# A change to a kernel

A Trainium2 kernel in raw Bass. Each change is traced through the code before it is run; then its result is given, and at the end why.

## The inputs

From the reference program:

~~~python
D_MODEL = 1024
BATCH = 1
SEQ = 256
DEPTH = 2
GRID_W = 64
CTX_LEN = 256
EPS = 1e-6
NEG_INF = -1e30
NA_HEADS = 8
NA_HEAD_DIM = 64
NA_WIDTH = NA_HEADS * NA_HEAD_DIM
NA_KH = 8
NA_KW = 16
SGU_GROUPS = 8
SGU_WIDTH = D_MODEL - NA_WIDTH
SGU_GROUP_DIM = SGU_WIDTH // SGU_GROUPS
SGU_CHUNK = 128
HYB_IN = 3 * NA_WIDTH + 2 * SGU_WIDTH
RET_HEADS = 8
RET_QK_DIM = D_MODEL // RET_HEADS
RET_V_DIM = 2 * RET_QK_DIM
RET_QK_WIDTH = RET_HEADS * RET_QK_DIM
RET_V_WIDTH = RET_HEADS * RET_V_DIM
RET_CHUNK = 128
RET_IN = 2 * RET_QK_WIDTH + 2 * RET_V_WIDTH
ROPE_BASE = 10000.0
D_FF = 2816
CONV_W = 3
N_EVEN = (DEPTH + 1) // 2
N_ODD = DEPTH // 2
N_META = 16
A_HEADS = 4
A_WIDTH = D_MODEL
A_HEAD_DIM = A_WIDTH // A_HEADS
A_CHUNK = 64
B_WIDTH = D_MODEL
B_BLOCKS = 8
B_BLOCK_DIM = B_WIDTH // B_BLOCKS
B_CONV = 4
LRU_C = 8.0
C_HEADS = D_MODEL // 128
C_QK_DIM = D_MODEL // (2 * C_HEADS)
C_V_DIM = 2 * C_QK_DIM
ROT_DIM = C_QK_DIM // 4
ROPE_THETA = 500000.0
Q_BLOCK = 128
def setup_inputs(seed=0):
    out = dict(first_inputs(seed))
    for name, value in second_inputs(seed + 1).items():
        if name != "x":
            out[name + "_2"] = value
    return out
def setup_inputs(seed=0):
    import zlib
    import numpy as np
    out = dict(_drawn_inputs(seed))
    spreads = {}
    factors = {'na_rpb': 21.572,
     'ffn_conv_b': 3.295,
     'lru_conv_b_2': 3.748,
     'lru_b_r_2': 64.0,
     'lru_b_i_2': 63.764,
     'c_lambda_2': 8.0,
     'c_subln_2': 3.688}
    for name, (base, spread) in spreads.items():
        noise = np.random.default_rng([zlib.crc32(name.encode()), seed]).standard_normal(out[name].shape)
        drawn = base * np.exp(spread * noise) if base else spread * noise
        out[name] = __import__('jax').numpy.asarray(drawn.astype(out[name].dtype))
    for name, factor in factors.items():
        out[name] = (out[name] * factor).astype(out[name].dtype)
    return out
~~~

## The kernel

This version passes the check below. Parts that the changes do not touch are left out, as marked.

~~~python
from contextlib import ExitStack
import math
import numpy as np
import concourse.bass as bass
from concourse import mybir
F32 = mybir.dt.float32
F32R = mybir.dt.float32r
ALU = mybir.AluOpType
ACT = mybir.ActivationFunctionType
AX = mybir.AxisListType
P = 128
D = 1024
DC = D // P
# ... lines 14 to 28 left out
    at, n = {}, 0
# ... lines 30 to 35 left out
        at[name] = n
# ... lines 37 to 44 left out
        self.cut = self.half * self.width // K
# ... lines 46 to 65 left out
def _number(projections):
    slot, tile, freed, before = 0, 0, {"act": 0, "dve": 0}, None
    for p in projections:
        p.slot0, p.tile0, p.freed0 = slot, tile, freed[p.freed_by]
        p.handover = (before, freed[before]) if before not in (None, p.freed_by) else None
        slot, tile = slot + p.n, tile + p.n * p.tiles
        freed[p.freed_by] += p.n
        before = p.freed_by
        p.last = False
# ... lines 75 to 90 left out
def each_slot(eng, p, body, peel=False, after=None):
    if after:
        for s in range(p.n):
            body(Step(p, None, s))
            after(s)
        return
    first = min(2, p.n) if p.peel or peel else 0
    pairs = (p.n - 1 - first) // 2
    if pairs < 2:
        pairs = 0
    for s in range(first):
        body(Step(p, None, s))
    if pairs:
        with eng.Fori(0, pairs) as i:
            for b in range(2):
                body(Step(p, i, first + b))
    for s in range(first + 2 * pairs, p.n):
        body(Step(p, None, s))
def stack_kernel(nc, t, out, layers):
    proj = _number(layers)
    ctx = ExitStack()
    with ctx:
        base = 16512
        def at(name, shape, offset, dt=F32):
            assert offset + 4 * int(np.prod(shape[1:])) <= 229344 - base, name
            return nc.alloc_sbuf_tensor_at(name, shape, dt, offset=base + offset)
        KB = 1024
# ... lines 118 to 121 left out
        HB = 4352 * 4
        h0 = 64 * KB
        c0 = h0 + 2 * HB
        at_const = [c0]
        def const(name, shape):
            t = at(name, shape, at_const[0])
            at_const[0] += (4 * int(np.prod(shape[1:])) + 31) // 32 * 32
            return t
        vec = const("vec", [P, NVEC])
        ident = const("ident", [P, P])
        ones = const("ones", [P, P])
        flip = const("flip", [P, P])
        swap_ret = const("swap_ret", [P, P])
        swap_c = const("swap_c", [P, P])
        head_sel = const("head_sel", [P, 4, P])
        one_row = const("one_row", [P, T2])
# ... lines 138 to 144 stand in the diff
        A = at_const[0]
        H_hi = {T1: at("Hhi512", [P, DC, T1], h0, F32R), SEQ: at("Hhi256", [P, 16, SEQ], h0, F32R),
                T2: at("Hhi272", [P, 16, T2], h0, F32R)}
        H_lo = {T1: at("Hlo512", [P, DC, T1], h0 + HB, F32R), SEQ: at("Hlo256", [P, 16, SEQ], h0 + HB, F32R),
                T2: at("Hlo272", [P, 16, T2], h0 + HB, F32R)}
# ... lines 150 to 153 left out
        root = at("root", [P, T1], nt0 + 6 * KB)
        rstd = at("rstd", [P, T1], nt0 + 8 * KB)
        nt = at("nt", [P, 2, T1], nt0 + 10 * KB)
# ... lines 157 to 163 stand in the diff
                T2: at("Flo272", [P, MLH, T2], A + 38 * KB, F32R)}
        cgu = at("cgu", [P, 2, 2, T1], A + 60 * KB)
        sg = at("sg", [P, 2, T1], A + 68 * KB)
# ... lines 167 to 169 left out
        u_sb = at("u_sb", [P, 4, T1], A + 8 * KB)
        v_sb = at("v_sb", [P, 4, 512], A + 16 * KB)
        k_sb = at("k_sb", [P, 4, T1], A + 24 * KB)
        q_sb = at("q_sb", [P, 4, T1], A + 32 * KB)
# ... lines 174 to 204 left out
        m0, m1 = h0 + 8 * 4 * T2, h0 + HB + 8 * 4 * T2
# ... lines 206 to 222 left out
        wk = ctx.enter_context(nc.psum_tensor("wk", [P, 4, 512], F32))
        acc = ctx.enter_context(nc.psum_tensor("acc", [P, 4, 512], F32))
        sems = {}
        def sem(name):
            sems[name] = ctx.enter_context(nc.semaphore(name))
            return sems[name]
# ... lines 229 to 244 left out
        def stream_weights(sp):
            for p in layers:
                src = t["w_" + p.name]
                def load(slot, r, value):
                    if value is not None:
                        sp.wait_ge(lo_done, 2 * value)
                    sp.dma_start(w_raw[:, r, 0:p.width], slot).then_inc(w_loaded[r], 16)
# ... lines 252 to 261 left out
        def split_hi(act, st):
# ... lines 263 to 269 left out
            for a, b in ((0, q.cut), (q.cut, q.width)):
                act.activation(w_hi[:, r, a:b], w_raw[:, r, a:b], ACT.Copy).then_inc(hi_done, 1)
# ... lines 272 to 280 left out
        def split_first(eng):
            q = layers[0]
            for i, (a, b) in enumerate(((0, q.cut), (q.cut, q.width))):
                if eng is nc.scalar:
                    eng.wait_ge(w_loaded[0], 16)
                    eng.activation(w_hi[:, 0, a:b], w_raw[:, 0, a:b], ACT.Copy).then_inc(hi_done, 1)
                else:
                    eng.wait_ge(hi_done, i + 1)
                    eng.tensor_tensor(w_lo[:, 0, a:b], w_raw[:, 0, a:b], w_hi[:, 0, a:b].bitcast(F32),
                                      ALU.subtract).then_inc(lo_done, 1)
        def project(pe, name, x_hi, x_lo, need=None, after=None):
# ... lines 292 to 294 left out
            def slot(st):
# ... lines 296 to 299 left out
                first = need is not None and st.i is None and st.b == 0
# ... lines 301 to 335 left out
        def load_biases(pool):
            rows = t["na_rpb"].tensor
            for s in range(2):
                for h in range(8):
                    src = bass.AP(rows, h * 465 + (5 - s) * 31 + 15 - 63, [[1, GRID_W], [31, 6], [1, GRID_W]])
# ... lines 341 to 346 left out
        def V(name, i=0, n=1):
            return vec[:, VEC[name] + i:VEC[name] + i + n]
        def Vd(name, i):
# ... lines 350 to 361 stand in the diff
                pool.dma_start(ada_ring[:, r, :], t["w_ada"][ADA_FIRST + r]).then_inc(ada_ring_loaded[r], 16)
# ... lines 363 to 443 stand in the diff
                for j in parts:
                    part, one = [(1, 1.0), (2, 0.0), (4, 1.0), (5, 0.0)][j]
                    ins = dve.scalar_tensor_tensor(gains[:, layer, j, s, :], mod[:, layer, 8 * part:8 * part + 8, s], one,
# ... lines 447 to 456 stand in the diff
        def ada_gain(layer, j):
            return lambda s, c: gains[:, layer, j, s, c:c + 1]
        def ada_shift(layer, part):
            return lambda s, c: mod[:, layer, 8 * part + c, s:s + 1]
        NORMS = [(T1, 0, BOTH, ada_gain(0, 0), ada_shift(0, 0)), (T1, 0, BOTH, ada_gain(0, 2), ada_shift(0, 3)),
                 (T1, 0, BOTH, ada_gain(1, 0), ada_shift(1, 0)), (SEQ, LAT, ONLY, ada_gain(1, 2), ada_shift(1, 3))]
        for name, i in [("norm_mix", 0), ("norm_mlp", 0), ("norm_mix", 8), ("norm_mlp", 8), ("norm_final", 0)]:
            NORMS.append((T2, X2, [(0, 0, T2)], lambda s, c, name=name, i=i: V(name, i + c), None))
# ... lines 465 to 471 left out
        def x_ready_for(eng, j, c):
# ... lines 473 to 476 left out
            else:
                p = proj[("ab_out1", "mlp0_out1", "c_out", "mlp1_out1")[j - 5]]
# ... lines 479 to 489 left out
        def act_norm(act, j, meanwhile=None):
            n, x0, groups, gain, shift = NORMS[j]
            if j == 0:
                act.wait_ge(s_vec, 16)
            for c in range(DC):
                x_ready_for(act, j, c)
                if c >= 2:
                    act.wait_ge(nsq_used, DC * j + c - 1)
                act.activation(sq[:, c % 2, 0:n], X[:, c, x0:x0 + n], ACT.Square).then_inc(nsq_ready, 1)
            act.wait_ge(nsq_used, DC * (j + 1))
            act.activation(root[:, 0:n], wk[:, 0, 0:n], ACT.Sqrt, bias=V("eps"), scale=1.0 / D).then_inc(root_ready, 1)
            if meanwhile:
                meanwhile()
            if j < 3:
                act.wait_ge(s_gain, j + 1)
            for c in range(DC):
                act.wait_ge(nt_ready, DC * j + c + 1)
                if c >= 2 and j != FINAL:
                    act.wait_ge(h_ready, DC * j + c - 1)
                if c >= 2 and j == FINAL:
                    act.wait_ge(s_out[c % 2], 16 * (c // 2))
                for i, (s, a, b) in enumerate(groups):
                    kw = {} if shift is None else {"bias": shift(s, c)}
                    ins = act.activation(n32[:, c % 2, a:b], nt[:, c % 2, a:b], ACT.Identity, scale=gain(s, c), **kw)
                ins.then_inc(n32_ready, 1)
                if j == FINAL:
                    continue
                act.wait_ge(n32_ready, DC * j + c + 1)
                act.activation(H_hi[n][:, c, 0:n], n32[:, c % 2, 0:n], ACT.Copy).then_inc(hhi_ready, 1)
        def dve_norm(dve, j, meanwhile=None):
            n, x0, groups, gain, shift = NORMS[j]
            dve.wait_ge(root_ready, j + 1)
            dve.reciprocal(rstd[:, 0:n], root[:, 0:n]).then_inc(rstd_ready, 1)
            if meanwhile:
                meanwhile()
            dve.wait_ge(rstd_ready, j + 1)
            def lo(c):
                dve.wait_ge(hhi_ready, DC * j + c + 1)
                dve.tensor_tensor(H_lo[n][:, c, 0:n], n32[:, c % 2, 0:n], H_hi[n][:, c, 0:n].bitcast(F32),
                                  ALU.subtract).then_inc(h_ready, 1)
            for c in range(DC):
                if c >= 2:
                    dve.wait_ge(n32_ready, DC * j + c - 1)
                dve.tensor_tensor(nt[:, c % 2, 0:n], X[:, c, x0:x0 + n], rstd[:, 0:n], ALU.mult).then_inc(nt_ready, 1)
                if c >= 1 and j != FINAL:
                    lo(c - 1)
            if j != FINAL:
                lo(DC - 1)
# ... lines 538 to 543 left out
        def dve_y(dve, name, add=None):
            p = proj[name]
            n = p.T
            def slot(st):
                split_lo(dve, st)
                for c in range(p.C):
# ... lines 550 to 552 left out
                    if add:
                        dve.wait_ge(freed["dve"], proj[add].freed0 + st.s + 1)
# ... lines 555 to 581 left out
        def pe_residual(pe, r):
            n = RES[r][0]
            pe.wait_ge(ysq_used, DC * (r + 1))
            pe.matmul(wk[:, 1, 0:n], ones[:, :], sq_acc[:, 0:n], start=True, stop=True).then_inc(ysum_ready, 1)
        def act_residual(act, r):
            n = RES[r][0]
            act.wait_ge(ysum_ready, r + 1)
            act.activation(root[:, 0:n], wk[:, 1, 0:n], ACT.Sqrt, bias=V("eps"), scale=1.0 / D).then_inc(yroot_ready, 1)
# ... lines 590 to 612 left out
        def act_ffn_in(act, layer, half):
            p = proj[ffn_name(layer, half, "in")]
            n, f0 = p.T, (2 * layer + half) * FFH
            def slot(st):
                split_hi(act, st)
                f, r = st.s + f0, st.parity()
                for c in range(2):
# ... lines 620 to 623 left out
                    act.activation(cgu[:, r, c, 0:n], acc_tile(p, r, c), ACT.Identity,
                                   bias=Vd("conv_b", m + layer * 44), scale=Vd("conv_w", m + (layer * 3 + 1) * 44))\
                        .then_inc(conv_mid, 1)
                act.wait_ge(conv_gate, f + 1)
                act.activation(sg[:, r, 0:n], cgu[:, r, 0, 0:n], ACT.Silu).then_inc(silu_done, 1)
            each_slot(act, p, slot)
        def dve_ffn_in(dve, layer, half):
# ... lines 631 to 634 left out
            def slot(st):
# ... lines 636 to 650 left out
        def pool_hidden(pool, p, f0, left, right, ready):
            n = p.T
            def slot(st):
# ... lines 654 to 676 left out
        def act_gelu(act, name, dst, func=ACT.Gelu_apprx_tanh, after=None):
            p = proj[name]
            def slot(st):
                split_hi(act, st)
                for c in range(2):
                    m = st.s * 2 + c
                    act.wait_ge(acc_ready, st.tile(c))
                    o = dst[:, m, 0:p.T] if st.i is None else dst[:, bass.ds(m, 1), 0:p.T]
                    ins = act.activation(o, acc_tile(p, st.parity(), c), func)
                    if c == 1:
                        ins.then_inc(freed["act"], 1)
            each_slot(act, p, slot, after=after)
        def dve_copy(dve, name, dst, m0=0, after=None):
            p = proj[name]
            def slot(st):
                split_lo(dve, st)
                for c in range(2):
                    m = st.s * 2 + (c + m0)
                    dve.wait_ge(acc_ready, st.tile(c))
                    o = dst[:, m, 0:p.T] if st.i is None else dst[:, bass.ds(m, 1), 0:p.T]
                    ins = dve.tensor_copy(o, acc_tile(p, st.parity(), c))
                    if c == 1:
                        ins.then_inc(freed["dve"], 1)
            each_slot(dve, p, slot, after=after)
        def dve_copy_tokens(dve, name, dst, after=None):
            p = proj[name]
            def slot(st):
                split_lo(dve, st)
                for j in range(2):
                    dve.wait_ge(acc_ready, st.tile(2 * j + 1))
                    o = dst[:, 2 * j:2 * j + 2, st.s * 256:st.s * 256 + 256] if st.i is None \
                        else dst[:, 2 * j:2 * j + 2, bass.ds(st.s * 256, 256)]
                    ins = dve.tensor_copy(o, acc[:, 2 * st.parity() + j, :].rearrange("p (c n) -> p c n", c=2))
                ins.then_inc(freed["dve"], 1)
            each_slot(dve, p, slot, after=after)
        def all_freed(eng, name):
            p = proj[name]
            eng.wait_ge(freed[p.freed_by], p.freed0 + p.n)
        sgu_sum, sgu_cent, sgu_sq, sgu_sqsum = sem("sgu_sum"), sem("sgu_centred"), sem("sgu_square"), sem("sgu_square_sum")
# ... lines 716 to 722 stand in the diff
            pe.wait_ge(s_const2, N_CONST2)
            all_freed(pe, "hyb_g")
# ... lines 725 to 737 stand in the diff
                for c in range(4):
                    mm = pe.transpose(turned(tt)[:, c * P:(c + 1) * P], g_sb[:, c, tt * P:(tt + 1) * P], ident[:, :])
                mm.then_inc(sgu_tr, 1)
            pe.wait_ge(sgu_copied, 4)
            for c in range(4):
# ... lines 743 to 746 left out
                for half in range(2):
                    g = 2 * c + half
                    for tt in range(4):
                        mm = pe.matmul(wk[64 * half:64 * half + 64, c % 2, tt * P:(tt + 1) * P],
                                       gT[:, tt, g * 64:(g + 1) * 64], sgu_w[:, g, :], start=True, stop=True)
                mm.then_inc(sgu_mixed, 1)
        def act_sgu(act):
            for c in range(4):
                act.wait_ge(sgu_cent, c + 1)
# ... lines 756 to 763 stand in the diff
            for c in range(4):
                act.wait_ge(sgu_gated, 2 * c + 2)
                act.activation(H_hi[T1][:, 4 + c, :], u_sb[:, c, :], ACT.Copy).then_inc(sgu_hi, 1)
        def dve_sgu(dve, link):
# ... lines 768 to 777 left out
            all_freed(dve, "hyb_u")
            dve.wait_ge(s_const2, N_CONST2)
            for c in range(4):
                dve.wait_ge(sgu_mixed, c + 1)
                bias = sgu_b[:, c, :].rearrange("p (a q) -> p a q", a=1).to_broadcast([P, 4, P])
                dve.tensor_tensor(sgu_t[:, c % 2, :].rearrange("p (n q) -> p n q", q=P),
                                  wk[:, c % 2, :].rearrange("p (n q) -> p n q", q=P), bias, ALU.add).then_inc(sgu_gated, 1)
                dve.wait_ge(sgu_gated, 2 * c + 1)
                dve.tensor_tensor(u_sb[:, c, :], u_sb[:, c, :], sgu_t[:, c % 2, :], ALU.mult).then_inc(sgu_gated, 1)
# ... lines 787 to 790 left out
        NU = 32
# ... lines 792 to 796 left out
        s_flip, s_flipped = sem("rpb_flip_ready"), sem("rpb_flipped")
        def pe_rpb(pe, first, last):
# ... lines 799 to 801 left out
            for b in range(first, last):
                if b >= 3:
                    pe.wait_ge(s_flipped, b - 2)
                pe.matmul(wk[:, b % 3, :], flip[:, :], flat[:, b * 512:(b + 1) * 512], start=True, stop=True)\
                    .then_inc(s_flip, 1)
        def act_rpb(act, first, last):
            flat = rpb[:, :, :, :].rearrange("p h j k -> p (h j k)")
            for b in range(first, last):
                act.wait_ge(s_flip, b + 1)
                act.activation(flat[:, b * 512:(b + 1) * 512], wk[:, b % 3, :], ACT.Copy).then_inc(s_flipped, 1)
        def pool_rpb(pool, link):
            pool.wait_ge(s_flipped, 6)
            for s in range(2):
# ... lines 815 to 818 left out
                ins = pool.affine_select(out=upper, in_=upper, compare_op=ALU.is_ge, fill=NEG, base=7 - 16,
                                         pattern=[[0, 48], [-1, 48]], channel_multiplier=1)
# ... lines 821 to 826 stand in the diff
                if u >= 2:
                    pe.wait_ge(at_scaled, u - 1)
                b = 64 * (h % 2)
                pe.matmul(acc[:, u % 2, 0:keys_of(u)], q_sb[b:b + 64, h // 2, tt * P:(tt + 1) * P],
                          k_sb[b:b + 64, h // 2, 0:keys_of(u)], start=True, stop=True).then_inc(at_s, 1)
            def turn(u):
# ... lines 833 to 835 left out
                for kt in range(keys_of(u) // P):
                    mm = pe.transpose(acc[:, 2 + u % 2, kt * P:(kt + 1) * P], s_sb[:, u % 3, kt * P:(kt + 1) * P], ident[:, :])
                mm.then_inc(at_tr, 1)
            def values(pair):
# ... lines 840 to 844 left out
                for kt in range(n):
                    mm = pe.matmul(wk[b:b + 64, pair % 2, 0:256], v_sb[:, kt, h * 64:h * 64 + 64], pT[:, pair % 2, kt, :],
# ... lines 847 to 851 left out
            for u in range(NU):
                if u + 2 < NU:
                    scores(u + 2)
# ... lines 855 to 862 stand in the diff
            def probs(u):
                act.wait_ge(at_max, u + 1)
# ... lines 865 to 868 left out
                act.activation(s, s, ACT.Exp, bias=tiny[:, m:m + 1], accum_out=tiny[:, m + 1:m + 2]).then_inc(at_exp, 1)
            def copy(u):
# ... lines 871 to 874 left out
                act.activation(pT[:, pair % 2, 0:n, (u % 2) * P:(u % 2) * P + P],
                               acc[:, 2 + u % 2, 0:n * P].rearrange("p (k q) -> p k q", q=P), ACT.Copy).then_inc(at_pt, 1)
            def hi(pair):
                act.wait_ge(at_o, pair + 1)
                h, x = pair // 2, (pair % 2) * CTX
                b = 64 * (h % 2)
                act.activation(H_hi[T1][b:b + 64, h // 2, x:x + 256], wk[b:b + 64, pair % 2, 0:256], ACT.Copy)\
# ... lines 882 to 891 stand in the diff
            hi(NU // 2 - 1)
        def dve_attn(dve, link):
            dve.wait_ge(s_rpb, 1)
            def scale(u):
                h, tt, s = u // 4, u % 4, s_sb[:, u % 3, :]
# ... lines 897 to 899 left out
                ins = dve.tensor_scalar(s[:, 0:CTX], acc[:, u % 2, 0:CTX], 0.125, None, ALU.mult)
                if tt >= 2:
                    j = 2 - 2 * (tt - 2)
                    for b in (0, 64):
                        ins = dve.scalar_tensor_tensor(
                            s[b:b + 64, CTX:T1], acc[b:b + 64, u % 2, CTX:T1], 0.125,
# ... lines 906 to 1013 left out
        def act_ret(act):
            def decay(h):
# ... lines 1016 to 1022 left out
                for kt in range(2):
                    act.activation(d[:, kt, :], dist[:, :], ACT.Exp, scale=V("decay", h), bias=tiny[:, B1 + 8 * kt + h:B1 + 8 * kt + h + 1])
                    act.activation(r_e[:, kt, :], dist[:, :], ACT.Exp, scale=tiny[:, NDEC + h:NDEC + h + 1],
                                   bias=tiny[:, B2 + 8 * kt + h:B2 + 8 * kt + h + 1])
                act.wait_ge(r_arg, 2 * h + 2)
                act.activation(d[:, 2:4, :], d[:, 2:4, :], ACT.Exp).then_inc(r_exp, 1)
            def copy(h):
                act.wait_ge(r_o, h + 1)
                act.activation(ro[:, h, :, :], wk[:, h % 2, :].rearrange("p (c n) -> p c n", c=2), ACT.Copy).then_inc(r_oc, 1)
            def root_of(h):
# ... lines 1033 to 1035 left out
                act.activation(r_rs[:, 0, :], wk[:, 3, 0:256], ACT.Sqrt, bias=V("eps"), scale=1.0 / 256).then_inc(r_root, 1)
# ... lines 1037 to 1041 left out
            def hi(h):
                act.wait_ge(r_mixed, 2 * h + 2)
                act.activation(H_hi[SEQ][:, 2 * h:2 * h + 2, :], r_mix[:, :, :], ACT.Copy).then_inc(r_hi, 1)
# ... lines 1045 to 1074 left out
        def dve_ret(dve):
            def arg(h):
# ... lines 1077 to 1079 left out
                dve.tensor_scalar(d, r_dist[:, 0, :, :], V("decay", h), None, ALU.mult).then_inc(r_arg, 1)
# ... lines 1081 to 1129 left out
        def act_mlp_in(act, layer, half):
            p = proj[f"mlp{layer}_in{half}"]
            g0 = (2 * layer + half) * p.n
            def slot(st):
# ... lines 1134 to 1143 left out
        def pool_mlp_in(pool, layer, half):
            p = proj[f"mlp{layer}_in{half}"]
            g0 = (2 * layer + half) * p.n
            def slot(st):
# ... lines 1148 to 1161 left out
        def dve_add(dve, name, after=None, meanwhile={}):
            p = proj[name]
            def slot(st):
# ... lines 1165 to 1167 left out
                for c in range(p.C):
# ... lines 1169 to 1171 left out
                    if after and c == 0:
                        dve.wait_ge(freed["dve"], proj[after].freed0 + st.s + 1)
# ... lines 1174 to 1201 left out
        AT = 64
# ... lines 1203 to 1276 left out
        def act_turn_values(act, vT, g0, banks, turns, which=range(6)):
            for i in which:
                (t0, n), half = TILES2[i // 2], i % 2
                act.wait_ge(s_vt, g0 + i + 1)
                act.activation(vT[0:n, i // 2, half * 512:half * 512 + 512], banks[0:n, 4 - turns + i % turns, :],
                               ACT.Copy).then_inc(s_vtc, 1)
# ... lines 1283 to 1325 left out
        def act_mlstm(act):
            act.wait_ge(s_aTc, 2)
            for h in range(MH):
                act.wait_ge(m_b, h + 1)
                for st, (t0, n) in enumerate(TILES2):
                    if h >= 1:
                        act.wait_ge(m_pt, 3 * (h - 1) + st + 1)
                    act.activation(m_Dk[0:n, st, t0:T2], wk[0:n, 0, t0:T2], ACT.Exp, scale=-1.0,
                                   bias=tiny[0:n, AT + 4 * st + h:AT + 4 * st + h + 1]).then_inc(m_D, 1)
# ... lines 1335 to 1338 left out
                act.activation(m_ad[:, :], acc[:, 3, 0:T2], ACT.Abs).then_inc(m_e, 1)
# ... lines 1340 to 1342 left out
                act.activation(m_rt[:, 0, :], acc[:, 3, 0:T2], ACT.Sqrt, bias=V("eps"), scale=1.0 / 256).then_inc(m_root, 1)
                act.wait_ge(m_out, 2 * h + 2)
                act.activation(H_hi[T2][:, 2 * h:2 * h + 2, :], m_h[:, :, :], ACT.Copy).then_inc(m_hi, 1)
# ... lines 1346 to 1389 left out
        def pe_lru(pe):
            for i in range(16):
# ... lines 1392 to 1395 left out
                pe.matmul(acc[:, i % 3, 0:T2], lru_w[:, which, c, :], XC[:, c, :], start=True, stop=True).then_inc(l_gate, 1)
        def act_lru(act):
            for i in range(16):
                c, which = i // 2, i % 2
                act.wait_ge(l_gate, i + 1)
                act.activation((R, I)[which][:, c, :], acc[:, i % 3, 0:T2], ACT.Sigmoid,
                               bias=V("lru_b_i" if which else "lru_b_r", c)).then_inc(l_act, 1)
# ... lines 1403 to 1414 left out
            act.activation(H_hi[T2][:, 8:16, :], XC[:, :, :], ACT.Copy).then_inc(l_hi, 1)
# ... lines 1416 to 1467 left out
        def pe_diff(pe):
# ... lines 1469 to 1498 left out
            def total(h):
                pe.wait_ge(c_sq, 2 * h + 2)
                pe.matmul(wk[:, 2 + h % 2, 0:T2], ones[:, :], csq[:, h % 2, :], start=True, stop=True).then_inc(c_var, 1)
# ... lines 1502 to 1512 left out
        def act_diff(act):
# ... lines 1514 to 1537 left out
            def square(h):
# ... lines 1539 to 1541 left out
                act.activation(co[:, h % 2, :], wk[:, 2 + h % 2, 0:T2], ACT.Copy).then_inc(c_sq, 1)
                act.activation(csq[:, h % 2, :], wk[:, 2 + h % 2, 0:T2], ACT.Square).then_inc(c_sq, 1)
            def root_of(h):
# ... lines 1545 to 1547 left out
                act.activation(crt[:, 0, :], wk[:, 2 + h % 2, 0:T2], ACT.Sqrt, bias=V("eps"), scale=1.0 / P).then_inc(c_root, 1)
            def hi(h):
                act.wait_ge(c_fin, 2 * h + 2)
                act.activation(H_hi[T2][:, h, :], co[:, h % 2, :], ACT.Copy).then_inc(c_hi, 1)
# ... lines 1552 to 1562 left out
        def dve_diff(dve, link):
# ... lines 1564 to 1571 left out
            def scale(w):
# ... lines 1573 to 1579 left out
                dve.scalar_tensor_tensor(s, acc[0:n, b:b + 2, 0:keys], 0.125, mask, ALU.mult, ALU.add).then_inc(c_scaled, 1)
# ... lines 1581 to 1610 left out
                    finish((w - 9) // 3)
                if w % 3 == 1 and w >= 10:
                    lo((w - 10) // 3)
# ... lines 1614 to 1621 stand in the diff
            dve_y(dve, ffn_name(layer, 0, "out"))
            dve_ffn_in(dve, layer, 1)
            dve_y(dve, ffn_name(layer, 1, "out"), add=ffn_name(layer, 0, "out"))
# ... lines 1625 to 1637 stand in the diff
                sp.wait_ge(n32_ready, DC * FINAL + c + 1)
                sp.dma_start(out[:, c, :], n32[:, c % 2, META:T2]).then_inc(s_out[c % 2], 16)
            for s in s_out:
                sp.wait_ge(s, 16 * DC // 2)
# ... lines 1642 to 1644 left out
        def _(sp):
            load_ada_first(sp)
            stream_weights(sp)
            store_out(sp)
        @block.scalar
# ... lines 1650 to 1666 stand in the diff
            for name in ("ret_k", "ret_v", "ret_q"):
                act_plain(act, name)
            act_gelu(act, "ret_g", rg, ACT.Silu)
# ... lines 1670 to 1672 left out
            act_norm(act, 3)
            act_ffn(act, 1, 3)
            act_norm(act, 4)
            act_plain(act, "ab_if")
            act_gates(act)
            act_plain(act, "ab_qk")
            act_plain(act, "ab_v")
            act_gelu(act, "ab_o", og, ACT.Sigmoid, after=lambda s: act_turn_values(act, vT, 0, wk, 2, TURNS[s]))
            act_plain(act, "ab_xb")
            act_gelu(act, "ab_gate", gate)
            act_mlstm(act)
            act_lru(act)
            act_plain(act, "ab_out1")
            act_norm(act, 5)
            act_mlp(act, 0)
            act_norm(act, 6)
            for name in ("c_q", "c_k", "c_v"):
                act_plain(act, name)
            act_diff(act)
            act_plain(act, "c_out")
            act_norm(act, 7)
            act_mlp(act, 1)
            act_norm(act, 8)
# ... lines 1696 to 1707 stand in the diff
            dve_residual(dve, 0)
            dve_norm(dve, 1)
            dve_ffn(dve, 0, 1)
            dve_norm(dve, 2, meanwhile=lambda: dve_mod_rest(dve, link, 1))
            dve_copy(dve, "ret_k", rk)
            dve_copy_tokens(dve, "ret_v", rv, after=lambda s: dve_rope(dve, rope_items(), [s], SEQ, rope_ret, r_rope, 0))
            dve_decays(dve)
            dve_copy(dve, "ret_q", rq)
            dve_plain(dve, "ret_g", after=lambda s: dve_rope(dve, rope_items(), [RH + s], SEQ, rope_ret, r_rope, 0))
# ... lines 1717 to 1719 left out
            dve_norm(dve, 3)
            dve_ffn(dve, 1, 3)
            dve_norm(dve, 4)
            dve_gates(dve, link)
            dve_copy(dve, "ab_qk", qk)
            dve_copy(dve, "ab_v", vF, after=lambda s: dve_gate_logs(dve, link, s))
            dve_plain(dve, "ab_o", after=lambda s: dve_gate_sums(dve, link, s))
            dve_copy(dve, "ab_xb", xb)
            dve_plain(dve, "ab_gate", after=lambda s: dve_lru_rate(dve, link) if s == 1 else None)
# ... lines 1729 to 1731 left out
            dve_add(dve, "ab_out1", after="ab_out0")
            dve_norm(dve, 5)
            dve_mlp(dve, 0)
            dve_norm(dve, 6)
            dve_copy(dve, "c_q", cq)
            dve_copy(dve, "c_k", ck, after=lambda s: dve_rope(dve, c_items(), (2 * s, 2 * s + 1), T2, rope_c, c_rope, 16))
            dve_copy(dve, "c_v", cvF, after=lambda s: dve_rope(dve, c_items(), (8 + 2 * s, 9 + 2 * s), T2, rope_c, c_rope, 16))
            dve_diff(dve, link)
            dve_add(dve, "c_out")
            dve_norm(dve, 7)
            dve_mlp(dve, 1)
            dve_norm(dve, 8)
        @block.gpsimd
        def _(pool):
            link = chain(pool, "pool")
            load_biases(pool)
            load_late_constants(pool)
            pool_rpb(pool, link)
# ... lines 1750 to 1756 stand in the diff
            pool_ffn(pool, 1, 3)
            load_second(pool)
            pool_mlstm(pool)
# ... lines 1760 to 1764 left out
        def _(pe):
            pe_norm(pe, 0)
            pe_ada_first(pe)
            pe_rpb(pe, 0, 3)
# ... lines 1769 to 1784 stand in the diff
            project(pe, "ret_k", *hyb, need=h_need(pe, 2))
            all_freed(pe, "ret_k")
            project(pe, "ret_v", *hyb, after=lambda s: pe_rope(pe, rope_items(), [s], SEQ, swap_ret, 0))
            project(pe, "ret_q", *ret)
            all_freed(pe, "ret_q")
            project(pe, "ret_g", *ret, after=lambda s: pe_rope(pe, rope_items(), [RH + s], SEQ, swap_ret, 0))
# ... lines 1791 to 1802 left out
            project(pe, "ab_o", *second, after=lambda s: pe_turn_values(pe, vF, 0, wk, 2, TURNS[s]))
# ... lines 1804 to 1824 left out
def _slots(w, cols=256):
    rows, m = w.shape
    return np.ascontiguousarray(w.reshape(rows // P, P, m // cols, cols).transpose(2, 1, 0, 3)
                                .reshape(m // cols, P, rows // P * cols))
def _chunks(v):
    return np.ascontiguousarray(v.reshape(-1, P).T)
def _packed(a):
    cols = np.zeros((P, NVEC), np.float32)
    def put(name, block):
        cols[:block.shape[0], VEC[name]:VEC[name] + block.shape[1]] = block
    both = np.stack([a["c"][0], a["c_ctx"]])
    put("c", both.reshape(2, DC, P).transpose(2, 1, 0).reshape(P, 2 * DC))
    for name, v in [("norm_g", a["norm_g"]), ("ada_b", a["ada_b"]), ("conv_w", a["ffn_conv_w"]), ("conv_b", a["ffn_conv_b"]),
# ... lines 1838 to 1840 left out
                    ("lru_lam", a["lru_lambda_2"]), ("subln", a["c_subln_2"])]:
        put(name, _chunks(v))
    put("decay", np.broadcast_to(a["ret_log_decay"].reshape(1, 16), (P, 16)))
# ... lines 1844 to 1849 stand in the diff
    for i, j in pairs:
        m[j, i] = -1.0
        m[i, j] = 1.0
    return m
def _constants():
    c = {"ident": np.eye(P, dtype=np.float32), "ones": np.ones((P, P), np.float32), "one_row": np.ones((P, T2), np.float32)}
    flip = np.zeros((P, P), np.float32)
    flip[np.arange(P), np.concatenate([np.arange(64)[::-1], 64 + np.arange(64)[::-1]])] = 1.0
# ... lines 1858 to 1860 left out
    sel = np.zeros((P, 4, P), np.float32)
# ... lines 1862 to 1864 left out
    tok = np.arange(SEQ)
    inv = (np.float32(10000.0) ** (-np.arange(32, dtype=np.float32) / np.float32(32))).astype(np.float32)
    ang = np.concatenate([(tok // GRID_W).astype(np.float32)[:, None] * inv, (tok % GRID_W).astype(np.float32)[:, None] * inv], -1)
    ang = np.concatenate([ang, ang], -1).T
    c["rope_ret"] = np.stack([np.cos(ang), np.sin(ang)], 1).astype(np.float32)
    inv2 = (np.float32(500000.0) ** (-np.arange(0, 16, 2, dtype=np.float32) / np.float32(16))).astype(np.float32)
# ... lines 1871 to 1933 left out
~~~

## The check

Each version is built for the chip and then run in the instruction-level simulator with its race detector on. The run must end, and the outputs must be finite and agree with the reference within bounds. A version can fail by a data race, a semaphore race, a deadlock, NaN or inf, wrong values, a read of memory that it has not written, or a refusal by the build. The simulator fills memory that was never written with NaN and refuses most reads of bytes that still belong to an earlier tile.

## Change 1, to the kernel above

~~~diff
--- before.py
+++ after.py
@@ -138,7 +138,6 @@
         rope_ret = const("rope_ret", [P, 2, SEQ])
         rope_c = const("rope_c", [P, 2, T2])
         dist = const("dist", [P, SEQ])
-        cvec = const("cvec", [P, DC, 2])
         mod = const("mod", [P, 2, 48, 2])
         gains = const("gains", [P, 2, 4, 2, DC])
         tiny = const("tiny", [P, 96])
@@ -157,7 +156,8 @@
         n32 = at("n32", [P, 2, T1], nt0 + 14 * KB)
         ada_first = [at("ada_first0", [P, 4, SLOT], A), at("ada_first1", [P, 4, SLOT], h0)]
         ada_ring = at("ada_ring", [P, 2, SLOT], nt0 + 18 * KB)
-        ada_sums = [at("ada_sums0", [P, 4, 2, 256], A + 32 * KB), at("ada_sums1", [P, 2, 2, 256], A + 58 * KB)]
+        ada_rows = [at("ada_rows0", [P, 2, 256], A + 32 * KB), at("ada_rows1", [P, 1, 256], h0 + 16 * KB)]
+        cvec = at("cvec", [P, DC, 32], h0 + HB + 16 * KB)
         F_hi = {T1: at("Fhi512", [P, FFH, T1], A + 16 * KB, F32R), SEQ: at("Fhi256", [P, FFH, SEQ], A + 16 * KB, F32R),
                 T2: at("Fhi272", [P, MLH, T2], A + 16 * KB, F32R)}
         F_lo = {T1: at("Flo512", [P, FFH, T1], A + 38 * KB, F32R), SEQ: at("Flo256", [P, FFH, SEQ], A + 38 * KB, F32R),
@@ -350,12 +350,12 @@
             return vec[:, bass.ds(i + VEC[name], 1)]
         ADA_FIRST, ADA_SLOTS = 8, 24
         s_cvec, s_gain, s_mod = sem("cvec_ready"), sem("gains_ready"), sem("mod_taken")
-        ada_loaded, ada_ring_loaded = [sem("ada_first_loaded0"), sem("ada_first_loaded1")], \
-            [sem("ada_ring_loaded0"), sem("ada_ring_loaded1")]
-        ada_done, ada_used = sem("ada_first_done"), sem("ada_ring_used")
+        ada_loaded = [sem(f"ada_first_loaded{i}") for i in range(4)]
+        ada_ring_loaded = [sem("ada_ring_loaded0"), sem("ada_ring_loaded1")]
+        ada_used, ada_staged, ada_done = sem("ada_slot_used"), sem("ada_rows_staged"), sem("ada_columns_done")
         def load_ada_first(sp):
             for s in range(ADA_FIRST):
-                sp.dma_start(ada_first[s // 4][:, s % 4, :], t["w_ada"][s]).then_inc(ada_loaded[s // 4], 16)
+                sp.dma_start(ada_first[s // 4][:, s % 4, :], t["w_ada"][s]).then_inc(ada_loaded[s // 2], 16)
         def load_ada_ring(pool):
             pool.wait_ge(s_flip, 6)
             for r in range(2):
@@ -363,81 +363,81 @@
         def load_ada_pairs(pool, first, last):
             with pool.Fori(0, (last - first) // 2) as i:
                 for r in range(2):
-                    pool.wait_ge(ada_used, 2 * i + (first - 1 + r))
+                    pool.wait_ge(ada_used, 2 * i + (ADA_FIRST + first - 1 + r))
                     pool.dma_start(ada_ring[:, r, :], t["w_ada"][bass.ds(2 * i + (ADA_FIRST + first + r), 1), :, :]
                                    .rearrange("a p n -> p (a n)")).then_inc(ada_ring_loaded[r], 16)
+        def dve_c(dve):
+            dve.memset(cvec[:, :, :], 0.0).then_inc(s_czero, 1)
         def act_c(act):
             act.wait_ge(s_vec, 16)
-            act.activation(cvec[:, :, :], V("c", 0, 16).rearrange("p (k s) -> p k s", s=2), ACT.Silu).then_inc(s_cvec, 1)
-        def ada_products(pe, w, bank, m):
+            act.wait_ge(s_czero, 1)
+            act.activation(cvec[:, :, 0:2], V("c", 0, 16).rearrange("p (k s) -> p k s", s=2), ACT.Silu).then_inc(s_cvec, 1)
+        s_czero = sem("cvec_zeroed")
+        def ada_rows_of(s):
+            return ada_rows[0][:, s % 2, :] if s < ADA_FIRST else ada_rows[1][:, 0, :]
+        def ada_bank(s):
+            return 2 - s % 2 if s < ADA_FIRST else 2
+        def ada_back(s):
+            return s - 1 if s < ADA_FIRST else s
+        def pe_ada_products(pe, s):
+            if s < ADA_FIRST:
+                w = ada_first[s // 4][:, s % 4, :]
+                if s == 0:
+                    pe.wait_ge(s_cvec, 1)
+                if s % 2 == 0:
+                    pe.wait_ge(ada_loaded[s // 2], 2 * 16)
+            else:
+                g = s - ADA_FIRST
+                w = ada_ring[:, g % 2, :]
+                pe.wait_ge(ada_ring_loaded[g % 2], 16 * (g // 2 + 1))
+                if g == 0:
+                    pe.wait_ge(s_flipped, 6)
+            if ada_back(s) > 0:
+                pe.wait_ge(ada_staged, ada_back(s))
             for k in range(DC):
-                mm = pe.matmul(wk[:, bank, 2 * m:2 * m + 2], w[:, (2 * k + m % 2) * P:(2 * k + m % 2 + 1) * P],
-                               cvec[:, k, :], start=k == 0, stop=k == DC - 1)
-            return mm
-        ADA_DVE = 8
-        ada_mac = sem("ada_chunk_added")
-        def ada_sum(j):
-            return ada_sums[0][:, j, :, :] if j < 4 else ada_sums[1][:, j % 2, :, :]
-        def dve_ada(dve, j):
-            if j == 0:
-                dve.wait_ge(s_cvec, 1)
-                dve.wait_ge(ada_loaded[1], 4 * 16)
-            if j >= 4:
-                g = j - 4
-                dve.wait_ge(ada_ring_loaded[g % 2], 16 * (g // 2 + 1))
-                if g >= 2:
-                    dve.wait_ge(ada_used, g - 1)
-            w = ada_first[1][:, j, :] if j < 4 else ada_ring[:, j % 2, :]
-            for k in range(DC):
-                for s in range(2):
-                    o, x, c = ada_sum(j)[:, s, :], w[:, k * 256:(k + 1) * 256], cvec[:, k, s:s + 1]
-                    if k == 0:
-                        dve.tensor_scalar(o, x, c, None, ALU.mult).then_inc(ada_mac, 1)
-                    else:
-                        dve.wait_ge(ada_mac, 16 * j + 2 * k + s - 1)
-                        dve.scalar_tensor_tensor(o, x, c, o, ALU.mult, ALU.add).then_inc(ada_mac, 1)
-        def pe_ada_sum(pe, j):
-            m = 8 + 2 * j if j < 4 else 16 + 2 * (j - 4)
-            if j == 4:
-                pe.wait_ge(s_mod, 1)
-            pe.wait_ge(ada_mac, 16 * (j + 1))
+                b = 32 * (k % 4)
+                mm = pe.matmul(wk[b:b + 32, ada_bank(s), 0:256], cvec[:, k, :], w[:, k * 256:(k + 1) * 256],
+                               start=k < 4, stop=k >= 4)
+            mm.then_inc(ada_used, 1)
+        def act_ada(act, first, last):
+            for s in range(first, last):
+                act.wait_ge(ada_used, s + 1)
+                if ada_back(s) > 0:
+                    act.wait_ge(ada_done, ada_back(s))
+                act.activation(ada_rows_of(s), wk[:, ada_bank(s), 0:256], ACT.Copy).then_inc(ada_staged, 1)
+        def pe_ada_columns(pe, s):
+            pe.wait_ge(ada_staged, s + 1)
+            if s in (ADA_FIRST, ADA_SLOTS):
+                pe.wait_ge(s_mod, 1 if s == ADA_FIRST else 2)
             for c in range(2):
-                for s in range(2):
-                    mm = pe.matmul(wk[:, 3, 2 * (m + c) + s:2 * (m + c) + s + 1], ada_sum(j)[:, s, c * P:(c + 1) * P],
-                                   ones[:, 0:1], start=True, stop=True)
-            if j >= 4:
-                mm.then_inc(ada_used, 1)
-            if j == 3:
-                mm.then_inc(ada_done, 1)
+                m = 2 * s + c
+                mm = pe.matmul(wk[:, 3, 2 * m:2 * m + 2], ada_rows_of(s)[:, c * P:(c + 1) * P], V("pad", 0, 2),
+                               start=True, stop=True)
+            mm.then_inc(ada_done, 1)
         def pe_ada_first(pe):
-            pe.wait_ge(s_cvec, 1)
-            pe.wait_ge(ada_loaded[0], 4 * 16)
-            for s in range(4):
-                for c in range(2):
-                    ada_products(pe, ada_first[0][:, s, :], 3, 2 * s + c)
-            for j in range(4):
-                pe_ada_sum(pe, j)
+            for s in range(ADA_FIRST + 1):
+                if s < ADA_FIRST:
+                    pe_ada_products(pe, s)
+                if s >= 1:
+                    pe_ada_columns(pe, s - 1)
         def pe_ada_ring(pe, first, last):
-            for e in range(first, last):
-                g = e // 2
-                if e % 2 == 0:
-                    pe.wait_ge(ada_ring_loaded[g % 2], 16 * (g // 2 + 1))
-                m = e + 2 * ADA_FIRST
-                mm = ada_products(pe, ada_ring[:, g % 2, :], 3 if m < 48 else 2, m % 48)
-                if e % 2 == 1:
-                    mm.then_inc(ada_used, 1)
-        def act_plain(act, name, meanwhile={}):
+            for s in range(ADA_FIRST + first, ADA_FIRST + last):
+                pe_ada_products(pe, s)
+                if s > ADA_FIRST:
+                    pe_ada_columns(pe, s - 1)
+        def act_plain(act, name, meanwhile={}, after=None):
             def slot(st):
                 split_hi(act, st)
                 if meanwhile:
                     meanwhile[st.s]()
-            each_slot(act, proj[name], slot)
+            each_slot(act, proj[name], slot, after=after)
         def dve_plain(dve, name, after=None):
             each_slot(dve, proj[name], lambda st: split_lo(dve, st), after=after)
         def dve_mod(dve, link, layer, m0, m1, parts):
             n = m1 - m0
             bias = V("ada_b", layer * 48 + m0, n).rearrange("p (m s) -> p m s", s=1).to_broadcast([P, n, 2])
-            dve.tensor_tensor(mod[:, layer, m0:m1, :], wk[:, 3 - layer, 2 * m0:2 * m1].rearrange("p (m s) -> p m s", s=2), bias,
+            a = 96 * layer
+            dve.tensor_tensor(mod[:, layer, m0:m1, :], wk[:, 3, a + 2 * m0:a + 2 * m1].rearrange("p (m s) -> p m s", s=2), bias,
                               ALU.add).then_inc(s_mod, 1)
             dve.wait_ge(s_mod, {(0, 0): 1, (0, 16): 2, (1, 0): 3}[layer, m0])
             for s in range(2):
@@ -447,10 +447,10 @@
                                                    V("norm_g", layer * 32 + j * 8, 8), ALU.add, ALU.mult)
             ins.then_inc(s_gain, 1)
         def dve_mod_first(dve, link):
-            dve.wait_ge(ada_done, 1)
+            dve.wait_ge(ada_done, ADA_FIRST)
             dve_mod(dve, link, 0, 0, 16, [0])
         def dve_mod_rest(dve, link, layer):
-            dve.wait_ge(ada_used, (ADA_SLOTS - ADA_FIRST) + layer * ADA_SLOTS)
+            dve.wait_ge(ada_done, (1 + layer) * ADA_SLOTS)
             dve_mod(dve, link, layer, 16 * (1 - layer), 48, [1, 2, 3] if layer == 0 else [0, 1, 2, 3])
         BOTH = [(1, 0, CTX), (0, CTX, T1)]
         ONLY = [(0, 0, SEQ)]
@@ -716,7 +716,7 @@
         sgu_root, sgu_norm, sgu_tr, sgu_copied = sem("sgu_root"), sem("sgu_normed"), sem("sgu_transposed"), sem("sgu_copied")
         sgu_mixed, sgu_gated, sgu_hi, sgu_lo = sem("sgu_mixed"), sem("sgu_gated"), sem("sgu_hi"), sem("sgu_lo")
         def turned(tt):
-            return wk[:, 2, :] if tt % 2 == 0 else acc[:, 0, :]
+            return acc[:, tt % 2, :]
         def pe_sgu(pe):
             for name in ("hyb_k", "hyb_q", "hyb_v"):
                 all_freed(pe, name)
@@ -725,13 +725,13 @@
             for c in range(4):
                 mm = pe.matmul(wk[:, 0, :], ones[:, :], g_sb[:, c, :], start=c == 0, stop=c == 3)
             mm.then_inc(sgu_sum, 1)
-            pe_ada_ring(pe, 16, 20)
+            pe_ada_ring(pe, 8, 10)
             for c in range(4):
                 pe.wait_ge(sgu_sq, c + 1)
                 pe.matmul(wk[:, 1, :], ones[:, :], sgu_t[:, c % 2, :], start=c == 0, stop=c == 3).then_inc(sgu_sqsum, 1)
             for tt in range(4):
                 if tt == 0:
-                    pe_ada_ring(pe, 20, 24)
+                    pe_ada_ring(pe, 10, 12)
                     pe.wait_ge(sgu_norm, 4)
                 if tt >= 2:
                     pe.wait_ge(sgu_copied, tt - 1)
@@ -756,8 +756,10 @@
                 if c >= 2:
                     act.wait_ge(sgu_sqsum, c - 1)
                 act.activation(sgu_t[:, c % 2, :], g_sb[:, c, :], ACT.Square).then_inc(sgu_sq, 1)
+            act_ada(act, ADA_FIRST + 8, ADA_FIRST + 10)
             act.wait_ge(sgu_sqsum, 4)
             act.activation(sgu_r[:, 0, :], wk[:, 1, :], ACT.Sqrt, bias=V("eps"), scale=1.0 / 512).then_inc(sgu_root, 1)
+            act_ada(act, ADA_FIRST + 10, ADA_FIRST + 12)
             for tt in range(4):
                 act.wait_ge(sgu_tr, tt + 1)
                 act.activation(gT[:, tt, :], turned(tt), ACT.Copy).then_inc(sgu_copied, 1)
@@ -821,6 +823,8 @@
                 if s == 0:
                     link(ins)
             ins.then_inc(s_rpb, 1)
+        def ada_at(u):
+            return 12 + 5 * u // 8, 12 + 5 * (u + 1) // 8
         def pe_attn(pe):
             def scores(u):
                 h, tt = u // 4, u % 4
@@ -855,8 +859,7 @@
                 turn(u)
                 if u % 2 == 0 and u >= 4:
                     values(u // 2 - 2)
-                e0, e1 = 24 + 5 * u // 4, 24 + 5 * (u + 1) // 4
-                pe_ada_ring(pe, e0, e1)
+                pe_ada_ring(pe, *ada_at(u))
             values(NU // 2 - 2)
             values(NU // 2 - 1)
         def act_attn(act):
@@ -882,10 +885,13 @@
                     .then_inc(at_hi, 1)
             for u in range(NU):
                 probs(u)
+                if u >= 1:
+                    act_ada(act, *(ADA_FIRST + g for g in ada_at(u - 1)))
                 if u >= 2:
                     copy(u - 2)
                 if u % 2 == 1 and u >= 5:
                     hi((u - 5) // 2)
+            act_ada(act, *(ADA_FIRST + g for g in ada_at(NU - 1)))
             copy(NU - 2)
             copy(NU - 1)
             hi(NU // 2 - 2)
@@ -1614,8 +1620,12 @@
         def act_ffn(act, layer, r):
             act_ffn_in(act, layer, 0)
             act_plain(act, ffn_name(layer, 0, "out"))
+            if layer == 0:
+                act_ada(act, ADA_FIRST + 36, ADA_FIRST + 38)
             act_ffn_in(act, layer, 1)
             act_y_squares(act, ffn_name(layer, 1, "out"), r)
+            if layer == 0:
+                act_ada(act, ADA_FIRST + 38, ADA_FIRST + 40)
             act_residual(act, r)
         def dve_ffn(dve, layer, r):
             dve_ffn_in(dve, layer, 0)
@@ -1625,13 +1635,18 @@
             dve_residual(dve, r)
         def pool_ffn(pool, layer, r):
             pool_ffn_in(pool, layer, 0)
+            if layer == 0:
+                load_ada_pairs(pool, 38, 40)
             pool_ffn_in(pool, layer, 1)
             pool_y_sum(pool, r)
         def pe_ffn_halves(pe, layer, j):
             pe_ffn(pe, layer, 0, j)
+            if layer == 0:
+                pe_ada_ring(pe, 36, 38)
             pe_ffn(pe, layer, 1, j)
             if layer == 0:
-                pe_ada_ring(pe, 76, 80)
+                pe_ada_ring(pe, 38, 40)
+                pe_ada_columns(pe, 2 * ADA_SLOTS - 1)
             pe_residual(pe, j)
         def store_out(sp):
             for c in range(DC):
@@ -1650,17 +1665,19 @@
         def _(act):
             load_constants(act)
             act_c(act)
-            act_norm(act, 0, meanwhile=lambda: split_first(act))
+            act_norm(act, 0, meanwhile=lambda: (split_first(act), act_ada(act, 0, ADA_FIRST)))
             act_rpb(act, 0, 3)
             act_gelu(act, "hyb_g", g_sb)
             act_rpb(act, 3, 6)
-            act_gelu(act, "hyb_u", u_sb)
-            for name in ("hyb_v", "hyb_k", "hyb_q"):
-                act_plain(act, name)
+            act_gelu(act, "hyb_u", u_sb, after=lambda s: act_ada(act, ADA_FIRST + s, ADA_FIRST + s + 1))
+            for i, name in enumerate(("hyb_v", "hyb_k", "hyb_q")):
+                act_plain(act, name, after=lambda s, i=i: act_ada(act, ADA_FIRST + 2 * i + s + 2, ADA_FIRST + 2 * i + s + 3))
             act_sgu(act)
             act_attn(act)
             act_y_squares(act, "hyb_out", 0)
+            act_ada(act, ADA_FIRST + 32, ADA_FIRST + 34)
             act_residual(act, 0)
+            act_ada(act, ADA_FIRST + 34, ADA_FIRST + 36)
             act_norm(act, 1)
             act_ffn(act, 0, 1)
             act_norm(act, 2)
@@ -1696,12 +1713,13 @@
         @block.vector
         def _(dve):
             link = chain(dve, "dve")
-            dve_norm(dve, 0, meanwhile=lambda: (split_first(dve), [dve_ada(dve, j) for j in range(4)], dve_mod_first(dve, link)))
-            dve_plain(dve, "hyb_g", after=lambda s: dve_ada(dve, 4) if s == 1 else None)
-            dve_plain(dve, "hyb_u", after=lambda s: dve_ada(dve, 5 + s))
-            dve_copy_tokens(dve, "hyb_v", v_sb, after=lambda s: dve_ada(dve, 7 + s))
-            dve_copy(dve, "hyb_k", k_sb, after=lambda s: dve_ada(dve, 9 + s))
-            dve_copy(dve, "hyb_q", q_sb, after=lambda s: dve_ada(dve, 11) if s == 0 else None)
+            dve_c(dve)
+            dve_norm(dve, 0, meanwhile=lambda: (split_first(dve), dve_mod_first(dve, link)))
+            dve_plain(dve, "hyb_g")
+            dve_plain(dve, "hyb_u")
+            dve_copy_tokens(dve, "hyb_v", v_sb)
+            dve_copy(dve, "hyb_k", k_sb)
+            dve_copy(dve, "hyb_q", q_sb)
             dve_sgu(dve, link)
             dve_attn(dve, link)
             dve_y(dve, "hyb_out")
@@ -1750,7 +1768,7 @@
             load_ada_ring(pool)
             load_ada_pairs(pool, 2, 34)
             pool_y_sum(pool, 0)
-            load_ada_pairs(pool, 34, 40)
+            load_ada_pairs(pool, 34, 38)
             pool_ffn(pool, 0, 1)
             pool_ret(pool)
             pool_y_sum(pool, 2)
@@ -1769,16 +1787,15 @@
             hyb = (lambda k: H_hi[T1][:, k, :], lambda k: H_lo[T1][:, k, :])
             for i, name in enumerate(("hyb_g", "hyb_u", "hyb_v", "hyb_k", "hyb_q")):
                 project(pe, name, *hyb, need=h_need(pe, 0) if i == 0 else None,
-                        after=(lambda s, i=i: pe_ada_sum(pe, 2 + 2 * i + s)) if i else
+                        after=(lambda s, i=i: pe_ada_ring(pe, 2 * i - 2 + s, 2 * i - 1 + s)) if i else
                         lambda s: pe_rpb(pe, 3, 6) if s == 0 else None)
             pe_sgu(pe)
             pe_attn(pe)
             project(pe, "hyb_out", *hyb, need=lambda k: pe.wait_ge(at_lo, NU // 2) if k < 4 else pe.wait_ge(sgu_lo, k - 3))
-            pe_ada_ring(pe, 64, 68)
+            pe_ada_ring(pe, 32, 34)
             pe_residual(pe, 0)
-            pe_ada_ring(pe, 68, 72)
+            pe_ada_ring(pe, 34, 36)
             pe_norm(pe, 1)
-            pe_ada_ring(pe, 72, 76)
             pe_ffn_halves(pe, 0, 1)
             pe_norm(pe, 2)
             ret = (lambda k: H_hi[T1][:, k, LAT:T1], lambda k: H_lo[T1][:, k, LAT:T1])
@@ -1844,6 +1861,10 @@
     put("lambda", np.broadcast_to(a["c_lambda_2"].reshape(1, 256), (P, 256)))
     put("if_bias", a["ab_if_bias_2"].reshape(2, 4).T)
     put("eps", np.full((P, 1), EPS, np.float32))
+    rows = np.zeros((P, 2), np.float32)
+    for j in range(4):
+        rows[32 * j, 0] = rows[32 * j + 1, 1] = 1.0
+    put("pad", rows)
     return cols
 def _swap(pairs):
     m = np.zeros((P, P), np.float32)
~~~

### Trace

1. Hunks in order.
 - Constants: `cvec` leaves the const area.
 - Tiles: `ada_sums` goes; `ada_rows0` (A+32 KB, 2 KB), `ada_rows1` (h0+16 KB, 1 KB) and `cvec` (h0+HB+16 KB, 1 KB) come.
 - Semaphores: four `ada_loaded`; `ada_used`, `ada_staged`, `ada_done`, `s_czero`. Pool waits get `ADA_FIRST +`.
 - Products: PE writes rows into wk bank 2 or 1, ACT copies them to SBUF, PE turns them into columns of bank 3. DVE sums are removed.
 - `dve_mod` reads bank 3 for both layers, and its waits move to `ada_done`.
 - SGU: `turned` uses acc banks 0 and 1; PE ring calls become (8,10) and (10,12); ACT gets `act_ada` calls after its squares and after its root.
 - Attention: `ada_at(u)` on PE and ACT.
 - FFN: ring slots 36 to 39 on PE and ACT, 38 and 39 on Pool.
 - Block programs: `act_ada` in norm 0 and after each hyb slot; DVE loses its `dve_ada` calls; Pool's second load ends at 38.
 - Host: `pad` columns hold a row selector.

2. Bytes. A slot is 8·256·4 = 8 KB, so `ada_first1` covers h0 to h0+32 KB. `HB` is 17,408 bytes, so `cvec` is at h0+33 KB to h0+34 KB, ending at `c0`. H_lo[T1] ends at h0+33 KB. `ada_rows1` lies at h0+16 to h0+17 KB, past H_hi[T1] and below H_lo. It does overlap `ada_first1` slot 2. Its first write is slot 8, behind `act.wait_ge(ada_used, 9)`, later on the PE queue than all eight first products. The visible tiles do not clash; lines 174 to 204 are not printed.

3. Is the arithmetic right? `dve_c` zeroes all 32 columns, and `act_c` waits `s_czero` before filling two of them. The stationary operand is [128,32], the moving one [128,256], and the output is partitions b to b+31 with b = 0, 32, 64, 96. k=0..3 start and k=4..7 add, each in its own quadrant. The Trainium skill's PSUM page clears written bits per bank and quadrant, so the four groups in one bank stay separate. Row 32j holds sample 0 and row 32j+1 sample 1; `rows` selects exactly these. Columns 2m and 2m+1 of bank 3 match the read at `a = 96 * layer`: m=24 gives 48+48 = 96 for slot 24. Whether `VEC` has a two-column `pad` entry is in lines not printed.

4. First slots, by hand.
 - s=0: PE waits `s_cvec` and `ada_loaded[0]` at 32, writes bank 2, `ada_used`=1.
 - s=1: bank 1, then columns(0) waits `ada_staged`≥1. ACT's slot 0 needs only `ada_used`≥1. It closes.
 - s=2: PE waits `ada_staged`≥1 for bank 2; ACT waits `ada_done`≥1 for rows 0, given by columns(0).
 - s=7, then columns(7): `ada_staged`≥8, `ada_done`=8. `dve_mod_first` then reads bank 3.
 `pe_rpb` afterwards may use banks 1 and 2, since PE has already waited for all eight stagings.

5. Ring slots within the projections. ACT does slots 8, 9 after hyb_u, 10, 11 after hyb_v, 12, 13 after hyb_k, 14, 15 after hyb_q. PE does the same numbers: i=1 gives g=0,1 and i=4 gives g=6,7. For s=8 PE waits `ada_staged`≥8 and `s_flipped`≥6, satisfied once ACT's rpb(3,6) has run ahead of hyb_u. Slot 9: PE waits `ada_staged`≥9, which ACT gives after hyb_u slot 0; columns(8) follows with `s_mod`≥1; ACT's slot 9 waits `ada_done`≥9. Each engine's wait is on something earlier in the other's queue. After hyb_q, `ada_staged` is 16, `ada_used` 16, `ada_done` 15.

6. Ring loads. Loading g needs product g-2 finished: `ada_used` ≥ 8+(g-2)+1. The code gives, for g = 2i+first+r, `2i + 8 + first - 1 + r` = 8+g-1. They agree. Loads 2 to 33, 34 to 37 and 38 to 39 cover 40 ring slots.

7. SGU on PE. After the sum matmuls comes `pe_ada_ring(pe, 8, 10)`, s = 16 and 17.
 - s=16: `ada_back(16)`=16, `ada_staged`≥16 holds. Product 16 gives `ada_used`=17. columns(15) gives `ada_done`=16.
 - s=17: `pe.wait_ge(ada_staged, ada_back(s))` with the value 17. Who raises it to 17? Only `act_ada` for slot 16.

 Only after this call does PE reach the loop with `.then_inc(sgu_sqsum, 1)`.

8. SGU on ACT. Slot 16 is in `act_ada(act, ADA_FIRST + 8, ADA_FIRST + 10)`, placed after the whole square loop. By hand:
 - c=0: waits `sgu_cent`≥1, writes sgu_t half 0.
 - c=1: waits `sgu_cent`≥2, writes half 1.
 - c=2: `if c >= 2: act.wait_ge(sgu_sqsum, c - 1)`, value 1. `sgu_sqsum` is 0 until PE issues its first square-sum matmul.

 Can ACT reach slot 16 anyway? No, its stream is in order and the loop precedes the call. Can PE pass the wait? No: `ada_staged` stays 16, since the earlier calls cover slots 0 to 15 only, as counted in step 5. PE's queue may pull weight loads ahead, but matmuls stay in program order, so no square-sum matmul overtakes product 17. PE waits for ACT and ACT waits for PE: a cycle on every schedule. The old `pe_ada_ring(pe, 16, 20)` here had no wait on ACT staging, so the two squares ahead were enough then.

9. Remaining places. `turned(tt)` on acc 0 and 1: tt=2 waits `sgu_copied`≥1, tt=3 waits ≥2, and pe_sgu waits 4 before mixing. The acc banks are free by the `all_freed` waits on k, q and v. In attention, slot 25 (u=9) brings columns(24), which waits `s_mod`≥2; the DVE call of `dve_mod_rest` for layer 0 is in unprinted lines, so that wait stays open. The FFN ring slots 36 to 39 follow the same hand-off, on PE after the half and on ACT after its plain out; nothing visible breaks there.

10. Weighing. No visible race or bad access comes before the SGU phase. The certain fault is the cycle at PE slot 17 (`ada_staged`≥17) against ACT's square c=2 (`sgu_sqsum`≥1). The unseen `VEC["pad"]` could only make a build refusal, and nothing printed shows one. The wait on `s_mod`≥2 comes later than the cycle. The forecast is a deadlock in the SGU phase.

Verdict before the run: it deadlocks (chance of passing: 3 in 100).

### Result

The version deadlocked.

~~~text
DeadlockException: Deadlock detected!
simulate(): machine quiescent with 42 timeline(s) still parked — deadlock:
  core 0 I-10036: parked on SemWait { wait: SyncWait { sync_type: semaphore, id: 125, ant_name: Some("ada_rows_staged"), wait_mode: sem_ge_imm, wait_value: Some(17), wait_reg: None }, receive_overhead_ns: 29 }
  core 0 I-1434: parked on SemWait { wait: SyncWait { sync_type: semaphore, id: 156, ant_name: Some("sgu_square_sum"), wait_mode: sem_ge_imm, wait_value: Some(1), wait_reg: None }, receive_overhead_ns: 8 }
[cut]
~~~

## Trying a fix

Steps 7 and 8 found it: `ada_rows_staged` at 17 is PE's wait before product 17, and `sgu_square_sum` at 1 is ACT's before square c=2. Staging must precede that square; moving ACT's call before the loop needs only matmuls PE issues before any square sum.

~~~diff
--- before.py
+++ after.py
@@ -752,4 +752,5 @@
                 mm.then_inc(sgu_mixed, 1)
         def act_sgu(act):
+            act_ada(act, ADA_FIRST + 8, ADA_FIRST + 10)
             for c in range(4):
                 act.wait_ge(sgu_cent, c + 1)
@@ -757,5 +758,4 @@
                     act.wait_ge(sgu_sqsum, c - 1)
                 act.activation(sgu_t[:, c % 2, :], g_sb[:, c, :], ACT.Square).then_inc(sgu_sq, 1)
-            act_ada(act, ADA_FIRST + 8, ADA_FIRST + 10)
             act.wait_ge(sgu_sqsum, 4)
             act.activation(sgu_r[:, 0, :], wk[:, 1, :], ACT.Sqrt, bias=V("eps"), scale=1.0 / 512).then_inc(sgu_root, 1)
~~~

ACT now stages slots 16 and 17 first. Slot 16 needs product 16 and columns(15); slot 17 needs product 17 and columns(16), all ahead of PE's square sums. The later pair, 18 and 19, follows square sums that PE has already issued. The patch adds no tile and changes no count. The main risk is a hidden second fault: columns(24) waits `s_mod` at 2 in attention, and the DVE call that raises it is not printed. Chance of passing: 73 in 100.

The patched version passed the check.

The pass confirms that staging slots 16 and 17 first ends the cycle, and that no second fault shows in the simulator; the patched version was not run on a chip. The patch cures the fault. Squares c=0 and c=1 now queue behind both slots. "Staging must precede that square" is too strong: moving `pe_ada_ring(pe, 8, 10)` below PE's square-sum loop would also break the cycle.

## Why change 1 failed

The deciding rule comes from the code: in two in-order streams, a wait may not stand ahead of something that the awaited step itself needs. Before the change, `ada_products` had no wait on ACT, so PE always reached the square sums. The Trainium skill's TensorE page keeps MATMULs in program order and calls ScalarE strict FIFO, so a chip would hang as well (not run).

The trace in hindsight. The forecast was right, by the true cause; steps 7 and 8 decided it, and they hold. Step 6 is false in "Loads 2 to 33, 34 to 37 and 38 to 39 cover 40 ring slots": those are 32 + 4 + 2 = 38, and ring slots 0 and 1 come from `load_ada_ring`. The conclusion about the loads stands. Step 3 is false in "m=24 gives 48+48 = 96 for slot 24": `m = 2 * s + c` makes m 48 for slot 24, so `2 * m` is 96, while m=24 would be column 48. The match with `a = 96 * layer` stands. Step 1 is false in "after each hyb slot": `hyb_g` and `hyb_out` get no `after` call. Step 9 is false in "on ACT after its plain out" for slots 38 and 39, which ACT stages after `act_y_squares`. Step 10 is false in "could only make a build refusal": as far as the print shows, a `pad` entry one column wide with another entry behind it would let `put` and `V("pad", 0, 2)` run into a neighbouring column, which could give wrong values. None of these touches the cycle. Step 9 left the `s_mod` ≥ 2 wait open on unprinted lines, and steps 3 and 10 left `VEC["pad"]` open. The patched version keeps both unchanged, so its pass settles both for the check.

To carry over. When a change makes one engine's work wait for another engine's staging step, write both instruction streams side by side at every interleaving point and check that the staging step is reachable without anything the waiting engine issues later.
